# A change to a kernel

A Trainium2 kernel in Tile. Each change is traced through the code before it is run; then its result is given, and at the end why.

## The inputs

From the reference program:

~~~python
D_MODEL = 1024
BATCH = 1
SEQ = 512
DEPTH = 2
DN_ALPHA = (2.0 * DEPTH) ** 0.25
DN_BETA = (8.0 * DEPTH) ** -0.25
LN_EPS = 1e-5
A_HEAD_DIM = 64
A_HEADS = (D_MODEL // 2) // A_HEAD_DIM
A_KV_HEADS = 2
IDX_HEADS = 4
IDX_DIM = 64
TOPK_MAX = 256
Q_BLOCK = 128
REL_BUCKETS = 32
REL_MAX_DIST = 128
B_HEADS = 4
B_VAL_DIM = (D_MODEL // 2) // B_HEADS
B_KEY_DIM = B_VAL_DIM // 2
GATE_RANK = 16
GATE_TAU = 16.0
GLA_CHUNK = 64
C_GROUP = 16
C_GROUPS = D_MODEL // C_GROUP
C_STATE = 64
MOE_GROUPS = 4
MOE_EXPERTS = 4
MOE_HIDDEN = 512
MOE_TOPK = 2
N_EVEN = (DEPTH + 1) // 2
N_ODD = DEPTH // 2
AB_SPLITS = (A_HEADS * A_HEAD_DIM, A_KV_HEADS * A_HEAD_DIM, A_KV_HEADS * A_HEAD_DIM,
             IDX_HEADS * IDX_DIM, IDX_DIM, IDX_HEADS,
             B_HEADS * B_KEY_DIM, B_HEADS * B_KEY_DIM, B_HEADS * B_VAL_DIM, GATE_RANK,
             B_HEADS * B_VAL_DIM)
AB_PROJ = 2644
AB_OUT = A_HEADS * A_HEAD_DIM + B_HEADS * B_VAL_DIM
~~~

The reference program's inputs, by name, type and shape:

~~~text
x: float32 [1, 512, 1024]
rel_bias: float32 [32, 8]
ab_w_in: float32 [1, 1024, 2644]
gla_gate_w2: float32 [1, 16, 256]
gla_gate_b: float32 [1, 256]
gla_norm_g: float32 [1, 512]
ab_w_out: float32 [1, 1024, 1024]
s5_w_in: float32 [1, 1024, 1024]
s5_lam_re: float32 [1, 64, 64]
s5_lam_im: float32 [1, 64, 64]
s5_log_dt: float32 [1, 64]
s5_b_re: float32 [1, 64, 64, 16]
s5_b_im: float32 [1, 64, 64, 16]
s5_c_re: float32 [1, 64, 16, 64]
s5_c_im: float32 [1, 64, 16, 64]
s5_d: float32 [1, 1024]
s5_glu_w1: float32 [1, 1024, 1024]
s5_glu_w2: float32 [1, 1024, 1024]
s5_w_out: float32 [1, 1024, 1024]
ln_mix_g: float32 [2, 1024]
ln_mix_b: float32 [2, 1024]
ln_ffn_g: float32 [2, 1024]
ln_ffn_b: float32 [2, 1024]
moe_r_coarse: float32 [2, 1024, 4]
moe_rb_coarse: float32 [2, 4]
moe_r_fine: float32 [2, 4, 1024, 4]
moe_rb_fine: float32 [2, 4, 4]
moe_w_gate: float32 [2, 4, 4, 1024, 512]
moe_w_up: float32 [2, 4, 4, 1024, 512]
moe_w_down: float32 [2, 4, 4, 512, 1024]
~~~

## The kernel

This version passes the check below. Parts that the changes do not touch are left out, as marked.

~~~python
import math
from contextlib import ExitStack
import concourse.bass as bass
import concourse.tile as tile
from concourse import mybir
from concourse._compat import with_exitstack
from concourse.masks import make_identity
F32 = mybir.dt.float32
F32R = mybir.dt.float32r
BF16 = mybir.dt.bfloat16
I32 = mybir.dt.int32
U8 = mybir.dt.uint8
AF = mybir.ActivationFunctionType
OP = mybir.AluOpType
# ... lines 15 to 17 left out
P = 128
D = 1024
KO = D // P
L = 512
NT = L // P
# ... lines 23 to 25 left out
SCORE_TAKEN = -3.4e38
# ... lines 27 to 35 left out
class Ctx:
    def __init__(self, tc, ctx):
# ... lines 38 to 64 left out
        self.before = k.tile([P, P], BF16, name="before")
        nc.gpsimd.affine_select(out=self.before, in_=self.ones, compare_op=OP.is_gt, fill=0.0, base=0,
                                pattern=[[1, P]], channel_multiplier=-1)
        self.n = 0
    def scope(self, es, name, bufs=1, side=None):
        return es.enter_context(self.tc.tile_pool(name=name, bufs=bufs, side=side or "left"))
# ... lines 71 to 86 left out
def rsqrt_eps(c, pool, out, var, n):
# ... lines 88 to 92 left out
    v.tensor_scalar(y, t.bitcast(I32), -0.5, 1597463007.0, op0=OP.mult, op1=OP.add)
    v.tensor_scalar_mul(h, t, -0.5)
    y = y.bitcast(F32)
    for i in range(3):
# ... lines 97 to 101 left out
        v.scalar_tensor_tensor(out if i == 2 else y, t, 1.5, y, op0=OP.add, op1=OP.mult)
# ... lines 103 to 113 left out
def normalize(eng, z, stats, g_bc, b_bc, out, view=lambda t: t):
    eng.scalar_tensor_tensor(z, z, stats[0], g_bc, op0=OP.subtract, op1=OP.mult)
    eng.scalar_tensor_tensor(out, view(z), stats[1], view(b_bc), op0=OP.mult, op1=OP.add)
# ... lines 117 to 123 left out
def even_mixer(c, x, w_in, rel_bias, gate_w2, gate_b, norm_g, w_out, ln_g, ln_b, rt, step):
    nc, tc = c.nc, c.tc
    acc = c.acc
    ab_s, a_s, i_s, d_s, v_s, o_s, b_s = (ExitStack() for _ in range(7))
    n_s = ExitStack()
    ngc = c.scope(n_s, "m_n").tile([P, 4], F32, name="ngc")
    ab = c.scope(ab_s, "m_ab")
# ... lines 131 to 141 left out
        for tb in range(NT):
# ... lines 143 to 150 left out
    lmask = ab.tile([P, P], F32, name="lmask")
    for t, fill in ((cmask, SCORE_MASK), (lmask, LOGIT_MASK)):
        nc.gpsimd.memset(t, 0.0)
        nc.gpsimd.affine_select(out=t, in_=t, compare_op=OP.is_ge, fill=fill, base=0,
                                pattern=[[-1, P]], channel_multiplier=1)
    gmask = ab.tile([P, P], I32, name="gmask")
    gm_f = pi.tile([P, P], F32, name="gm_f")
    nc.gpsimd.memset(gm_f, 1.0)
    nc.gpsimd.affine_select(out=gm_f, in_=gm_f, compare_op=OP.is_ge, fill=0.0, base=0,
# ... lines 160 to 167 left out
    far = ab.tile([P, 8], F32, name="far")
    nc.scalar.dma_start(far, bcast_row(rel_bias[31]))
    nc.gpsimd.tensor_scalar_mul(far, far, 8.0)
    w2 = pi.tile([P, 256], F32, name="w2")
    nc.scalar.dma_start(w2[64:80], gate_w2)
    gb = ab.tile([P, 2], F32, name="gb")
    with nc.allow_non_contiguous_dma(reason="768 values"):
        nc.scalar.dma_start(gb, gate_b.rearrange("(j p) -> p j", p=P))
        nc.scalar.dma_start(ngc, norm_g.rearrange("(j p) -> p j", p=P))
    rrow = pi.tile([8, 384], F32, name="rrow")
    nc.gpsimd.tensor_copy(rrow[:, 255:384], rb_row[:, 0:1].to_broadcast([8, 129]))
    n0 = 1
    while n0 < 256:
# ... lines 181 to 184 left out
        nc.gpsimd.tensor_copy(rrow[:, 256 - n1:256 - n0], rb_row[:, b:b + 1].to_broadcast([8, n1 - n0]))
        n0 = n1
    rr_d = c.dram.tile([8, P, 384], F32, name="rr_d")
    nc.gpsimd.dma_start(rr_d, rrow[:, None, :].to_broadcast([8, P, 384]))
# ... lines 189 to 210 left out
            c.mm3(ps, (xh[:, k, s], xl[:, k, s]), [t[:, k] for t in w], k == 0, k == KO - 1)
        return ps
    def turned(src, rows_=P):
        ps = c.psum().rearrange("p (t n) -> p t n", t=NT)
        for tb in range(NT):
            nc.tensor.transpose(ps[:, tb], src[:, tb * P:(tb + 1) * P], c.ident)
        return ps
    iq = pi.tile([P, 2, L], F32, name="iq")
    ikx = pi.tile([P, L], F32, name="ikx")
    ik2 = pi.tile([P, L], F32, name="ik2")
    vT = pi.tile([P, L], F32, name="vT")
    v_tm = ab.tile([P, NT, P], F32, name="v_tm")
    iw = ab.tile([P, NT, 4], F32, name="iw")
    aq = [ab.tile([P, 4, L], F32R, name=f"aq{i}") for i in "hl"]
    ak = [ab.tile([P, L], F32R, name=f"ak{i}") for i in "hl"]
    sel = [lmask] + [ab.tile([P, (tb + 1) * P], F32, name=f"sc{tb}") for tb in range(1, NT)]
    def scores(tb):
        n, sc = (tb + 1) * P, sel[tb]
        for h in range(4):
            ps = c.psum()
            q = slice((h % 2) * 64, (h % 2) * 64 + 64)
            nc.tensor.matmul(ps[:, :n], iq[q, h // 2, tb * P:(tb + 1) * P], (ik2 if h % 2 else ikx)[q, :n],
                             start=True, stop=True)
            r = pi.tile([P, 512], F32, tag="relu", name=f"relu{tb}{h}", bufs=2)
            nc.scalar.activation(r[:, :n], ps[:, :n], AF.Relu)
            if h == 0:
                nc.vector.tensor_scalar_mul(sc, r[:, :n], iw[:, tb, 0:1])
            else:
                nc.vector.scalar_tensor_tensor(sc, r[:, :n], iw[:, tb, h:h + 1], sc,
# ... lines 240 to 252 stand in the diff
        for _ in range(nbest):
            next(best, None)
        step(nstep)
    S = acc.rearrange("p t d -> p (t d)").rearrange("p (j k n) -> p j k n", j=2, k=8)
    def states(ch):
        tb, r = ch // 2, slice((ch % 2) * 64, (ch % 2) * 64 + 64)
        ps = c.psum()
        for j in range(2):
            nc.tensor.matmul(ps[:, j * 256:(j + 1) * 256], ke_tm[r, tb, j * P:(j + 1) * P],
                             bv[r, tb, j * 256:(j + 1) * 256], start=True, stop=True)
        for j in range(2):
            for s in range(2):
                k = slice(s * 64, s * 64 + 64)
                e = slice(s * P, (s + 1) * P)
                nc.vector.scalar_tensor_tensor(
                    S[k, j, ch + 1, e], S[k, j, ch, e], decay[k, j, ch:ch + 1],
                    ps[k, j * 256 + s * P:j * 256 + (s + 1) * P], op0=OP.mult, op1=OP.add)
    cv = lambda t: t.rearrange("p (c j) -> p c j", j=64)
    with tc.manual_schedule(engines={nc.tensor.engine, nc.vector.engine, nc.scalar.engine}):
        step(2)
        for tb in range(NT):
            def put(b0, ps, tb=tb):
                s = (slice(None), slice(b0, b0 + 4), slice(tb * P, (tb + 1) * P))
                c.split(xh[s], xl[s], ps)
            transpose_tiles(c, acc[:, tb], put)
        w = unit("wiq", (columns(0, 128), raw_i[:, :, 0:128]), (columns(128, 256), raw_i[:, :, 128:256]))
        step(2)
        ps = project(w, 0)
        nc.scalar.copy(iq[:, 0], ps)
        w_ik = unit("wik", (columns(0, 64), raw_i[:, :, 256:320]),
                    (lambda t: t[:, :, 64:96].rearrange("p k (a b) -> p k a b", a=2),
                     raw_bg[:, :, None, :].to_broadcast([P, KO, 2, 16])),
                    (lambda t: t[:, :, 96:128].rearrange("p k (a b) -> p k a b", a=8),
                     raw_i[:, :, None, 320:324].to_broadcast([P, KO, 8, 4])),
                    (columns(128, 256), raw_i[:, :, 324:452]))
        step(2)
        ps = project(w, 1)
        nc.scalar.copy(iq[:, 1], ps)
        raw_a = load((512, 640), (1092, 1348))
        step(2)
        ps = project(w_ik, 0)
        nc.scalar.copy(ikx, ps)
        nc.sync.dma_start(ik2[64:128], ikx[0:64])
        w_q = unit("wq0", queries(0, 0), queries(1, P))
        step(2)
        ps = project(w_ik, 1)
        nc.scalar.copy(vT, ps)
        nc.scalar.activation(iw, turned(ikx)[:, :, 96:100], AF.Copy, scale=1.0 / 16.0)
        pz = []
        for j in range(2):
            pz.append(c.psum())
            nc.tensor.matmul(pz[j], w2[64:80, j * P:(j + 1) * P], ikx[64:80], start=True, stop=True)
        scores(1)
        step(1)
        ps = project(w_q, 0)
        c.split(aq[0][:, 0], aq[1][:, 0], ps)
        nc.scalar.copy(v_tm, turned(vT))
# ... lines 310 to 316 stand in the diff
        i_s.close()
        pd = c.scope(d_s, "m_d")
        qd = pd.tile([P, 2, L], F32, name="qd")
        ki = pd.tile([P, 2, L], F32, name="ki")
        ke_tm = pd.tile([P, NT, 256], F32, name="ke_tm")
        decay = pd.tile([P, 2, 8], F32, name="decay")
        z, a, e = ([acc[:, i, j * L:(j + 1) * L] for j in range(2)] for i in range(3))
        reset = acc[:, 3, 0:L]
        nc.gpsimd.memset(reset, 1.0)
        nc.gpsimd.memset(cv(reset)[:, :, 0:1], 0.0)
# ... lines 327 to 339 stand in the diff
            nc.scalar.activation(a[j], a[j], AF.Ln, bias=1.0)
# ... lines 341 to 347 stand in the diff
        raw_v = load((1604, 2116))
        for j in range(2):
            nc.scalar.activation(e[j], a[j], AF.Exp, scale=1.0 / 16.0)
            nc.vector.tensor_copy(decay[:, j], cv(e[j])[:, :, 63])
# ... lines 352 to 376 stand in the diff
        for i in range(4):
            if nxt[i]:
                ws.append(unit(nxt[i][0], (columns(0, 256), nxt[i][1])))
            hs = slice((i % 2) * 256, (i % 2) * 256 + 256)
            for tb in range(NT):
                ps = rows(ws[i], tb)
                if i == 0 and tb < 2:
                    nc.scalar.copy(ke_tm[:, :, tb * P:(tb + 1) * P], turned(z[tb]))
                    if tb == 1:
                        nc.gpsimd.memset(S, 0.0)
                if pv is None:
                    pv = c.scope(v_s, "m_v")
                    bv = pv.tile([P, NT, 512], F32, name="bv")
                    gs = pv.tile([P, NT, 512], F32, name="gs")
                if i < 2:
                    nc.scalar.copy(bv[:, tb, hs], ps)
                else:
# ... lines 394 to 400 stand in the diff
        ol = po_.tile([P, KO, L], F32R, name="ol")
        pb_ = c.scope(b_s, "m_b", side="right")
        toep = pb_.tile([P, 8, 256], F32, name="toep")
        nc.sync.dma_start(toep, bass.AP(tensor=rr_d.tensor, offset=rr_d.offset + 127,
                                        ap=[[383, P], [P * 384, 8], [1, 256]]))
        scb = [pb_.tile([P, P], F32, name=f"scb{i}") for i in range(4)]
        for t in scb:
            nc.gpsimd.memset(t, 0.0)
        class Block:
            def __init__(self, tb):
                t = lambda nm, *s: pb_.tile([P, *s], F32, tag=nm, name=f"{nm}{tb}", bufs=2)
                self.tb, self.ts, self.n = tb, slice(tb * P, (tb + 1) * P), (tb + 1) * P
                self.rsum, self.rmin, self.rinv = t("rsum", 8), t("rmin", 8), t("rinv", 8)
                self.po, self.lt, self.pt = None, {}, {}
            def bias(self, h):
                tb, n = self.tb, self.n
                bm = self.lt[h] = pb_.tile([P, 512], F32, tag="lt", name=f"lt{tb}{h}", bufs=6)
# ... lines 418 to 424 stand in the diff
                ps = c.psum()
                c.mm3(ps[:, :n], [t[q, j, self.ts] for t in aq], [t[q, :n] for t in ak], True, True)
                lt, m = self.lt[h], self.rmin[:, h:h + 1]
                nc.vector.tensor_tensor_reduce(out=lt[:, :n], in0=ps[:, :n], in1=lt[:, :n], op0=OP.add,
                                               op1=OP.min, scale=-0.125, scalar=3.0e38, accum_out=m)
                nc.scalar.activation(lt[:, :n], lt[:, :n], AF.Exp, scale=-1.0, bias=m,
                                     accum_out=self.rsum[:, h:h + 1])
            def turn(self, h):
                pt = self.pt[h] = pb_.tile([P, NT, P], F32, tag="pt", name=f"pt{self.tb}{h}", bufs=3)
                def put(b0, ps):
                    if h % 2:
                        nc.vector.tensor_copy(pt[:, :ps.shape[1]], ps)
                    else:
                        nc.scalar.copy(pt[:, :ps.shape[1]], ps)
                transpose_tiles(c, self.lt[h][:, :self.n], put, nblk=self.tb + 1)
            def values(self, h):
                if self.po is None:
                    self.po = c.psum()
                for b in range(self.tb + 1):
                    nc.tensor.matmul(self.po[:, h * 64:(h + 1) * 64], self.pt[h][:, b],
                                     v_tm[:, b, (h // 4) * 64:(h // 4 + 1) * 64], start=(b == 0), stop=(b == self.tb))
            def scale(self):
                o = self.o = pb_.tile([P, 512], F32, tag="o", name=f"o{self.tb}")
                nc.vector.reciprocal(self.rinv, self.rsum)
                nc.vector.tensor_mul(o.rearrange("p (h d) -> p h d", h=8),
                                     self.po.rearrange("p (h d) -> p h d", h=8),
                                     self.rinv[:, :, None].to_broadcast([P, 8, 64]))
            def finish(self):
                transpose_tiles(c, self.o, lambda b0, ps: c.split(
                    oh[:, 0:4, self.ts], ol[:, 0:4, self.ts], ps), nblk=4)
        def linear():
            mv = pb_.tile([P, NT, 4, 2], F32, name="gmv")
            rs = pb_.tile([P, 4 * NT], F32, name="grs")
            for tb in range(NT):
                ts, pb = slice(tb * P, (tb + 1) * P), c.psum()
                for i in range(5):
# ... lines 461 to 476 left out
                    yield
# ... lines 478 to 481 left out
                yield
# ... lines 483 to 485 left out
            yield
            mv = mv.rearrange("p t h s -> p (t h) s")
            rsqrt_eps(c, pb_, rs, mv[:, :, 1], 4 * NT)
            yield
            for tb in range(NT):
                for h in range(4):
                    o, i = bv[:, tb, h * P:(h + 1) * P], 4 * tb + h
                    nc.vector.tensor_scalar(o, o, mv[:, i, 0:1], rs[:, i:i + 1], op0=OP.subtract, op1=OP.mult)
                nc.vector.tensor_mul(bv[:, tb], bv[:, tb], gs[:, tb])
                yield
                s = (slice(None), slice(4, 8), slice(tb * P, (tb + 1) * P))
                transpose_tiles(c, bv[:, tb], lambda b0, ps: c.split(oh[s], ol[s], ps), nblk=4)
                yield
# ... lines 499 to 503 left out
        for i in range(-2, len(todo) + 6):
            tb, h = at(i + 2)
            if h is not None:
                if h == 0 and tb:
                    blocks.append(Block(tb))
                blocks[tb].bias(h)
# ... lines 510 to 516 left out
            if h is not None:
                blocks[tb].turn(h)
# ... lines 519 to 527 left out
            fill(1, 1)
        for _ in linear:
# ... lines 530 to 535 left out
        raw, hs = c.raw(KO * 512).rearrange("p (k n) -> p k n", k=KO), slice(half * 512, half * 512 + 512)
        nc.sync.dma_start(raw, w_out.rearrange("(ko p) n -> p ko n", p=P)[:, :, hs])
        for k in range(4):
            nc.scalar.activation(raw[:, 4 + k], raw[:, 4 + k], AF.Copy, scale=ngc[:, k:k + 1])
        return raw
    out_projection(c, oh, ol, load_out, ln_g, ln_b, rt, step)
    o_s.close()
    n_s.close()
def by_k(t):
    return t.rearrange("q (p k) -> q k p", k=KO)
class Router:
    def __init__(self, c, es, ln_g, ln_b, r_coarse, rb_coarse, r_fine, rb_fine, name):
        self.c, self.name = c, name
        nc = c.nc
        self.pool = pool = c.scope(es, name)
        self.R = pool.tile([P, KO, 2, 20], F32, name=name + "R")
        self.rb = pool.tile([P, 20], F32, name=name + "rb")
        self.gb = pool.tile([P, 2, KO], F32, name=name + "gb")
        R = self.R[:, :, 0]
        with nc.allow_non_contiguous_dma(reason="router columns"):
            nc.gpsimd.dma_start(R[:, :, 0:4], r_coarse.rearrange("(p k) g -> p k g", p=P))
            for g in range(4):
                nc.gpsimd.dma_start(R[:, :, 4 + 4 * g:8 + 4 * g], r_fine[g].rearrange("(p k) e -> p k e", p=P))
            nc.gpsimd.dma_start(self.rb[:, 0:4], bcast_row(rb_coarse))
            nc.gpsimd.dma_start(self.rb[:, 4:20], bcast_row(rb_fine.rearrange("g e -> (g e)")))
            for i, v in enumerate((ln_g, ln_b)):
                nc.gpsimd.dma_start(self.gb[:, i], v.rearrange("(p k) -> p k", p=P))
        self.rg = pool.tile([P, 20], F32, name=name + "rg")
        self.lg = pool.tile([P, NT, 20], F32, name=name + "lg")
        self.h_d = c.dram.tile([L, D], F32, name=name + "h_d")
# ... lines 566 to 572 stand in the diff
                             start=(k == 0), stop=(k == KO - 1))
        nc.vector.tensor_copy(self.rg, ps[:, 0:20])
        nc.vector.tensor_add(self.rb, self.rb, ps[:, 20:40])
    def turn(self, tb, pool):
        c, nc = self.c, self.c.nc
        zT = pool.tile([P, KO, P], F32, tag="zT", name=f"{self.name}zT{tb}", bufs=2)
        z = by_k(c.acc[:, tb])
        for b0 in (0, 4):
            ps = c.psum().rearrange("p (b t) -> p b t", b=4)
            for b in range(4):
                nc.tensor.transpose(ps[:, b], z[:, b0 + b], c.ident)
            nc.scalar.copy(zT[:, b0:b0 + 4], ps)
        return zT
    def logits(self, tb, zT, stats, pool):
        c, nc = self.c, self.c.nc
        t = pool.tile([P, 21], F32, tag="lgt", name=f"{self.name}lgt{tb}", bufs=2)
        nc.vector.scalar_tensor_tensor(t[:, 20:21], stats[0], -1.0, stats[1], op0=OP.mult, op1=OP.mult)
        nc.vector.scalar_tensor_tensor(t[:, :20], self.rg, t[:, 20:21], self.rb, op0=OP.mult, op1=OP.add)
        ps = c.psum()
        for k in range(KO):
            nc.tensor.matmul(ps[:, :20], zT[:, k], self.R[:, k, 0], start=(k == 0), stop=(k == KO - 1))
        nc.vector.scalar_tensor_tensor(self.lg[:, tb], ps[:, :20], stats[1], t[:, :20], op0=OP.mult, op1=OP.add)
    def norm(self, tb, stats, g_bc, b_bc, pool):
        c, nc = self.c, self.c.nc
        z = c.acc[:, tb]
        h = pool.tile([P, D], F32, tag="ln_h", name=f"{self.name}h{tb}", bufs=2)
        h_k = h.rearrange("p (k q) -> p k q", k=KO)
        if tb < NT - 1:
            normalize(nc.vector, z, stats, g_bc, b_bc, h_k, by_k)
        else:
            nc.gpsimd.tensor_scalar(z, z, stats[0], stats[1], op0=OP.subtract, op1=OP.mult)
# ... lines 604 to 607 left out
    def first_max(self, v, out, m, tmp):
        nc, w = self.c.nc, self.c.w4
        nc.vector.tensor_reduce(m, v, axis=AX.X, op=OP.max)
        nc.vector.tensor_tensor(tmp, v, m[:, :, None].to_broadcast([P, NT, 4]), op=OP.is_equal)
        nc.vector.tensor_mul(tmp, tmp, w)
        nc.vector.tensor_reduce(self.mw, tmp, axis=AX.X, op=OP.max)
        nc.vector.tensor_tensor(out, tmp, self.mw[:, :, None].to_broadcast([P, NT, 4]), op=OP.is_equal)
    def route(self):
# ... lines 616 to 624 left out
        fm, rp, m8 = t("fm", NT, 16), t("rp", NT, 16), t("m8", NT, 8)
        v.tensor_scalar(ohg, ohg, -1.0, 3.0e38, op0=OP.add, op1=OP.mult)
        by_g = lambda x: x.rearrange("p t (g e) -> p t g e", g=4)
        v.tensor_tensor(by_g(fm), by_g(lf), ohg[:, :, :, None].to_broadcast([P, NT, 4, 4]), op=OP.add)
        for tb in range(NT):
            v.max(m8[:, tb], fm[:, tb])
        v.tensor_copy(key[:, :, 0:2], m8[:, :, 0:2])
        for tb in range(NT):
            v.match_replace(rp[:, tb], in_to_replace=key[:, tb], in_values=fm[:, tb], imm_value=3.3e38)
        s16, g16 = t("sel", NT, 16, dt=BF16), t("gate", NT, 16)
        v.tensor_scalar(s16, rp, 3.2e38, None, op0=OP.is_gt)
        eg, gw, w2 = t("eg", NT, 4), t("gw", NT), t("w2", NT)
        v.tensor_sub(g16, fm, m8[:, :, 0:1].to_broadcast([P, NT, 16]))
        v.tensor_sub(eg, gl, gm[:, :, None].to_broadcast([P, NT, 4]))
        v.tensor_sub(w2, m8[:, :, 1], m8[:, :, 0])
# ... lines 640 to 642 left out
        for tb in range(NT):
# ... lines 644 to 649 left out
        v.scalar_tensor_tensor(self.pos, ps[:, :NT], -9999.0, s16, op0=OP.add, op1=OP.mult)
        v.tensor_scalar_add(self.pos, self.pos, 9999.0)
        self.tok = t("tok", NT, 2, dt=BF16)
        nc.gpsimd.tensor_copy(self.tok[:, :, 0], c.pid[:, 0].to_broadcast([P, NT]))
        for tb in range(NT):
# ... lines 655 to 657 left out
        def weights():
            v.tensor_reduce(gw, eg, axis=AX.X, op=OP.add)
            v.scalar_tensor_tensor(gw, w2, 1.0, gw, op0=OP.add, op1=OP.mult)
            v.reciprocal(gw, gw)
            v.tensor_mul(g16, g16, s16)
            v.tensor_mul(g16, g16, gw[:, :, None].to_broadcast([P, NT, 16]))
# ... lines 664 to 678 left out
    def one_hot(self, pos, name):
        d = self.pool.tile([P, NT, P], BF16, tag="onehot", name=name, bufs=2)
        self.c.nc.vector.tensor_tensor(d, self.c.slot_i[:, None, :].to_broadcast([P, NT, P]),
                                       pos[:, :, None].to_broadcast([P, NT, P]), op=OP.is_equal)
# ... lines 683 to 690 left out
    def read_tokens(self, ds, idx, idxf):
# ... lines 692 to 695 left out
        nc.vector.scalar_tensor_tensor(idxf, q[:, :, 0], 4096.0, q[:, :, 1], op0=OP.add, op1=OP.add)
        nc.vector.tensor_copy(idx, idxf)
    def read_gates(self, ds, auxs, gcol):
        self.c.nc.vector.tensor_reduce(gcol, self.column_sums(ds, lambda e, tb: auxs[e][:, tb], 3),
                                       axis=AX.X, op=OP.add)
class Experts:
    def __init__(self, c, es, rt, weights, name):
        self.c, self.rt, self.w, self.name = c, rt, weights, name
# ... lines 704 to 723 left out
    def gather(self, n, idx):
        x = self.xe[n % 2]
        self.c.nc.gpsimd.indirect_dma_start(
            out=x, out_offset=None, in_=self.rt.h_d[:, :],
            in_offset=bass.IndirectOffsetOnAxis(ap=idx, axis=0), bounds_check=L - 1, oob_is_err=False)
        return x
    def turn(self, name, x):
# ... lines 731 to 757 left out
    def rows(self, name, py, idxf, gcol):
# ... lines 759 to 762 left out
        for half in range(2):
            hs = slice(half * 512, (half + 1) * 512)
            nc.scalar.activation(yh[:, hs], py[half], AF.Copy, scale=gcol)
            nc.vector.scalar_tensor_tensor(yl[:, hs], py[half], gcol, yh[:, hs].bitcast(F32),
                                           op0=OP.mult, op1=OP.subtract)
# ... lines 768 to 779 left out
    def beyond(self):
        c, nc, tc, rt, n = self.c, self.c.nc, self.c.tc, self.rt, self.name
        pool = rt.pool
        most = nc.values_load(rt.most[0:1, 0:1], min_val=0, max_val=L)
# ... lines 784 to 788 left out
        with tc.If(most > P):
            with tc.For_i(0, 16, 1) as e:
                nc.vector.tensor_copy(pos, rt.pos[:, :, bass.ds(e, 1)].rearrange("p t o -> p (t o)"))
                nc.vector.tensor_copy(aux, rt.aux[:, :, bass.ds(e, 1), :].rearrange("p t o n -> p t (o n)"))
                ws = [w.rearrange("g e a b -> (g e) a b")[bass.ds(e, 1)].rearrange("o a b -> (o a) b")
                      for w in self.w]
                for r in range(1, NT):
                    nc.vector.tensor_scalar_add(pos, pos, -float(P))
                    ds = [rt.one_hot(pos, f"{n}bd{r}")]
                    rt.read_tokens(ds, idx, idxf)
                    rt.read_gates(ds, [aux], gcol)
                    x = self.turn(f"{n}b{r}", self.gather(r, idx))
# ... lines 801 to 813 left out
    def run(self):
        c, rt, n = self.c, self.rt, self.name
# ... lines 816 to 822 left out
        def gather(e):
            return self.gather(e, rt.idx[:, e:e + 1])
        load(0)
        with c.tc.manual_schedule(engines={c.nc.tensor.engine, c.nc.scalar.engine, c.nc.vector.engine}):
            rt.route()
            tokens, gates = rt.slots(0, 2)
# ... lines 829 to 831 left out
            rt.weights()
            gates()
            x = self.turn(f"{n}0", xs[0])
            for i in range(1, 4):
                split(0, i)
            for e in range(16):
# ... lines 838 to 845 left out
                more = rt.slots(e + 2, 2) if e < 14 and e % 2 == 0 else ()
# ... lines 847 to 852 left out
                if e + 1 < 16:
                    x = self.turn(f"{n}{e + 1}", xs[e + 1])
# ... lines 855 to 867 left out
                ys[e] = self.rows(f"{n}{e}", py, rt.idxf[:, e:e + 1], rt.gcol[:, e:e + 1])
# ... lines 869 to 876 left out
def exp_parts(nc, pool, x, n, name):
    v = nc.vector
    t = lambda nm, dt=F32: pool.tile([P, n], dt, tag="exp_" + nm, name=f"{name}_{nm}")
# ... lines 880 to 882 left out
    v.tensor_scalar(k, x, 1.0 / math.log(2.0), 12582912.0, op0=OP.mult, op1=OP.add)
    v.tensor_scalar_add(k, k, -12582912.0)
    yield
    ln2 = float.fromhex("0x1.62ep-1")
    for part in (ln2, math.log(2.0) - ln2):
        v.scalar_tensor_tensor(x, k, -part, x, op0=OP.mult, op1=OP.add)
    v.tensor_scalar_mul(q, x, 1.0 / 5040.0)
    yield
    for d in (720.0, 120.0, 24.0, 6.0, 2.0, 1.0):
        v.scalar_tensor_tensor(q, q, 1.0 / d, x, op0=OP.add, op1=OP.mult)
    v.tensor_scalar(two, k, 127.0, 8388608.0, op0=OP.add, op1=OP.mult)
# ... lines 894 to 896 left out
def s5_setup(c, lam_re, lam_im, log_dt, b_re, b_im, c_re, c_im, d_skip, store):
    nc = c.nc
    v, gp = nc.vector, nc.gpsimd
    with ExitStack() as es:
        pool = c.scope(es, "su")
        t = lambda nm, *s, **k: pool.tile([P, *s], F32, name="su_" + nm, **k)
        q = {}
        for nm, src in (("lr", lam_re), ("li", lam_im), ("dt", log_dt)):
            row = pool.tile([32, P], F32, tag="row", name="su_row" + nm)
            if nm == "dt":
                two = pool.tile([32, 2], F32, name="su_two")
                nc.scalar.dma_start(two, src.rearrange("(j g) -> j g", g=2))
                v.tensor_copy(row.rearrange("j (g p) -> j g p", g=2), two[:, :, None].to_broadcast([32, 2, 64]))
            else:
                nc.scalar.dma_start(row, src.rearrange("(j g) p -> j (g p)", g=2))
            ps = c.psum()
            nc.tensor.transpose(ps[:, :32], row, c.ident[:32, :32])
            q[nm] = t(nm, 32)
            v.tensor_copy(q[nm], ps[:, :32])
        lr, li, dt = q["lr"], q["li"], q["dt"]
        dcol = pool.tile([32, 32], F32, name="su_d")
        with nc.allow_non_contiguous_dma(reason="1024 values"):
            nc.scalar.dma_start(dcol, d_skip.rearrange("(j r) -> r j", r=32))
        eye = pool.tile([32, 2, 16], F32, name="su_eye")
        v.tensor_copy(eye, c.ident[0:32, 0:32].rearrange("p (g c) -> p g c", g=2))
        v.tensor_add(eye[:, 0], eye[:, 0], eye[:, 1])
        yield
        tmp = {e: [t(f"tmp{i}{n}", 256) for i in range(2)] for e, n in ((v, "v"), (gp, "g"))}
        def cmul(eng, out, a, b, conj=False):
            n, dims = math.prod(out[0].shape[1:]), "xyz"[:len(out[0].shape) - 1]
# ... lines 927 to 938 stand in the diff
        x, th, mag, r8, nr = t("x", 32), t("th", 32), t("mag", 32), t("r8", 32), t("nr", 32)
        v.tensor_mul(x, lr, dt)
        v.tensor_mul(th, li, dt)
        two_k, e1 = yield from exp_parts(nc, pool, x, 32, "su_emg")
        v.scalar_tensor_tensor(mag, e1, 1.0, two_k, op0=OP.add, op1=OP.mult)
        v.tensor_mul(r8, mag, mag)
        v.tensor_mul(r8, r8, r8)
        v.tensor_mul(r8, r8, r8)
        yield
        n, k = t("n", 32), t("k", 32)
        v.tensor_scalar(n, th, 1.0 / TWO_PI, 12582912.0, op0=OP.mult, op1=OP.add)
        v.tensor_scalar_add(n, n, -12582912.0)
        for cc in (C1, C2, C3):
            v.scalar_tensor_tensor(th, n, -cc, th, op0=OP.mult, op1=OP.add)
        v.tensor_scalar(th, th, 3.1415925, -3.1415925, op0=OP.min, op1=OP.max)
        u, w = t("u", 2, 32), t("w", 2, 32)
        yield
        nc.scalar.activation(u[:, 1], th, AF.Sin)
        nc.scalar.activation(k, th, AF.Sin, scale=0.5)
        yield
        v.tensor_mul(k, k, k)
        v.tensor_scalar_mul(k, k, 2.0)
        v.tensor_scalar(u[:, 0], k, -1.0, 1.0, op0=OP.mult, op1=OP.add)
        v.tensor_mul(e1, e1, two_k)
        v.tensor_scalar_add(two_k, two_k, -1.0)
        v.tensor_add(e1, e1, two_k)
        v.tensor_mul(k, k, mag)
        v.tensor_sub(nr, e1, k)
        yield
# ... lines 968 to 973 left out
        while m < 8:
            cmul(v, [PW[:, i, m + 1:2 * m + 1] for i in range(2)], [PW[:, i, 1:m + 1] for i in range(2)],
                 [PW[:, i, m:m + 1].to_broadcast([P, m, 32]) for i in range(2)])
            m *= 2
            yield
# ... lines 979 to 981 left out
        yield
        cmul(v, [EL[:, i, 1] for i in range(2)], [u[:, i] for i in range(2)], [u[:, i] for i in range(2)])
        for T in (EL, EH):
# ... lines 985 to 989 left out
            while m < 8:
                cmul(v, [T[:, i, m + 1:2 * m + 1] for i in range(2)], [T[:, i, 1:m + 1] for i in range(2)],
                     [T[:, i, m:m + 1].to_broadcast([P, m, 32]) for i in range(2)])
                m *= 2
                yield
# ... lines 995 to 999 left out
        yield
# ... lines 1001 to 1005 left out
        v.tensor_mul(k, nr, li)
        v.tensor_sub(x, x, k)
        v.tensor_mul(cf[:, 1], x, den)
        yield
        Bz = [t(f"Bz{i}", 2, 2, 2, 16) for i in range(2)]
        for x in Bz:
            gp.memset(x, 0.0)
        K = pool.tile([32, 2, 15, 16], F32, name="su_K")
        gp.memset(K, 0.0)
        kd = c.dram.tile([NB, 32, 4, 240], F32, name="kd")
        def load(b):
            B, cr = t(f"B{b}", 2, 4, 16, tag="B"), t(f"cr{b}", 2, 2, 64, tag="cr")
            for i in range(2):
                nc.sync.dma_start(B[:, i], (b_re, b_im)[i][8 * b:8 * b + 8].rearrange("(j g) p c -> (g p) j c", g=2))
                src = (c_re, c_im)[i][8 * b:8 * b + 8].rearrange("g c p -> (g c) p")
                nc.sync.dma_start(cr[:, i], bass.AP(tensor=src.tensor, offset=src.offset, ap=[
                    list(src.ap[0]), [0, 2], list(src.ap[1])]))
            return B, cr
        def columns(b, i, n):
            return lambda first, half: store[b][:, first:first + i * 4 * n].rearrange(
                "p (i j n) -> p i j n", i=i, j=4)[:, :, 2 * half:2 * half + 2]
        loaded, late = load(0), []
        yield
        for b in range(NB):
            B, cr = loaded
            Bb, C = (t(f"{nm}{b}", 2, 4, 16, tag=nm) for nm in ("Bb", "C"))
            j4 = slice(4 * b, 4 * b + 4)
            cmul(gp, [Bb[:, i] for i in range(2)], [B[:, i] for i in range(2)],
                 [cf[:, i, j4, None].to_broadcast([P, 4, 16]) for i in range(2)])
            ps = c.psum().rearrange("p (i j g c) -> p i j g c", i=4, j=4, g=2)
# ... lines 1036 to 1041 stand in the diff
            if b + 1 < NB:
                loaded = load(b + 1)
            for half in range(2):
                js, jl = slice(4 * b + 2 * half, 4 * b + 2 * half + 2), slice(2 * half, 2 * half + 2)
                nm = f"{b}{half}"
                over = lambda X, i: X[:, i, jl, None, :].to_broadcast([P, 2, 8, 16])
                power = lambda i, first: PW[:, i, first:first + 8, js].rearrange("p s j -> p j s")[
                    :, :, :, None].to_broadcast([P, 2, 8, 16])
                bp = t("bp" + nm, 2, 2, 8, 16, tag="bp", bufs=2)
                cmul(gp, [bp[:, i] for i in range(2)], [over(Bb, i) for i in range(2)],
                     [power(i, 1) for i in range(2)])
                bz = Bz[half]
                for i in range(2):
                    for g in range(2):
                        r = slice(g * 64, g * 64 + 64)
                        gp.tensor_copy(bz[r, i, :, g], Bb[r, i, jl])
                yield
                for x in late:
                    x()
                    yield
                cw = t("cw" + nm, 2, 2, 8, 16, tag="cw")
                cmul(gp if b % 2 else v, [cw[:, i] for i in range(2)], [over(C, i) for i in range(2)],
                     [power(i, 0) for i in range(2)], conj=True)
                yield
                er = t("er" + nm, 3, 2, 64, tag="er")
                e_low = lambda i: EL[:, i, 1:9, js].rearrange("p s j -> p j s")[:, :, None, :].to_broadcast([P, 2, 8, 8])
                e_high = lambda i: EH[:, i, 0:8, js].rearrange("p s j -> p j s")[:, :, :, None].to_broadcast([P, 2, 8, 8])
                gp.tensor_copy(er[:, 2], r8[:, js, None].to_broadcast([P, 2, 64]))
                gp.memset(er[:, 2, :, 0:1], 0.0)
                cmul(v, [er[:, i].rearrange("p j (h l) -> p j h l", h=8) for i in range(2)],
                     [e_low(i) for i in range(2)], [e_high(i) for i in range(2)])
                def turn(b=b, half=half, bp=bp, cw=cw, er=er, nm=nm):
                    o1 = t("o1" + nm, 2, 2, P, tag="o1")
                    transpose_tiles(c, bp.rearrange("p i j s c -> p (i j s c)"),
                                    lambda b0, ps: nc.scalar.copy(o1.rearrange("p i j n -> p (i j) n"), ps), nblk=4)
                    nc.sync.dma_start(columns(b, 2, P)(0, half), o1)
                    nc.sync.dma_start(columns(b, 2, P)(1024, half), cw.rearrange("p i j s c -> p i j (s c)"))
                    nc.sync.dma_start(columns(b, 3, 64)(3072, half), er)
                def taps(b=b, half=half, bz=bz, cw=cw):
                    for j in range(2):
                        ps = c.psum()
                        for i in range(2):
# ... lines 1084 to 1089 stand in the diff
                    nc.sync.dma_start(kd[b, :, 2 * half:2 * half + 2], K.rearrange("p j s c -> p j (s c)"))
                    if half:
                        rows = kd[b].rearrange("(g c) j n -> g c j n", g=2)
                        for g in range(2):
                            dst = store[b][:, 2048:3072].rearrange("(s c) (j g n) -> g s c j n", s=8, j=4, g=2)[g]
# ... lines 1095 to 1101 stand in the diff
def s5_mixer(c, xT, x_done, w_in, store, glu_w1, glu_w2, w_out, ln_g, ln_b, rt):
    nc = c.nc
    xh, xl = xT
    c_s = ExitStack()
    def wsplit(pool, name, n, bufs=2):
        h = pool.tile([P, KO, n], F32R, tag="wh", name=name + "_h", bufs=bufs)
        l = pool.tile([P, KO, n], F32R, tag="wl", name=name + "_l", bufs=bufs)
        return h, l
    def load(w, lo, hi):
        t = c.raw(KO * (hi - lo)).rearrange("p (k n) -> p k n", k=KO)
        nc.sync.dma_start(t, w.rearrange("(k p) n -> p k n", p=P)[:, :, lo:hi])
        return t
    def load_cg(w, lo, hi):
        t = c.raw(KO * (hi - lo)).rearrange("p (k n) -> p k n", k=KO)
        for k in range(KO):
            nc.sync.dma_start(t[:, k], w[k * P:(k + 1) * P, lo:hi].rearrange("(g c) n -> c g n", c=16))
        return t
    pg = c.scope(c_s, "s_g")
    gh = pg.tile([P, KO, L], F32R, name="gh")
    gl = pg.tile([P, KO, L], F32R, name="gl")
    with ExitStack() as es:
        pool = c.scope(es, "s_a")
        u_d = c.dram.tile([NB, 8, P, 64], F32, name="u_d")
        y_d = c.dram.tile([NB, 8, P, 64], F32, name="y_d")
        t = lambda nm, b, *s, bufs=1: pool.tile([P, *s], F32, tag=nm, name=f"s_{nm}{b}", bufs=bufs)
        wv = {}
        def block_in(b):
            if b % 4 == 0:
                wv["raw"] = load(w_in, b * P, (b + 4) * P)
            if b % 2 == 0:
# ... lines 1132 to 1143 left out
        def block_mid(b):
# ... lines 1145 to 1160 left out
            eb = e[:, None, :].to_broadcast([P, 2, 256])
            def rotate(V, sign, out):
# ... lines 1163 to 1165 left out
                for i in range(2):
                    nc.vector.tensor_tensor(out[:, i], A[:, i], B[:, i], op=OP.add if i == sign else OP.subtract)
            rotate(V, 0, A)
            for i in range(2):
                nc.vector.tensor_tensor_scan(Z[:, i], r8, A[:, i], 0.0, op0=OP.mult, op1=OP.add)
# ... lines 1171 to 1192 left out
    rt.prepare()
# ... lines 1194 to 1220 left out
    out_projection(c, zh, zl, load_out, ln_g, ln_b, rt)
    z_s.close()
def out_projection(c, oh, ol, load, ln_g, ln_b, rt, step=lambda n: None):
    nc, acc = c.nc, c.acc
    with ExitStack() as es:
# ... lines 1226 to 1231 left out
        for half in range(2):
# ... lines 1233 to 1237 left out
        def project(tb, half):
# ... lines 1239 to 1243 left out
            nc.vector.scalar_tensor_tensor(zs, zs, ALPHA, ps, op0=OP.mult, op1=OP.add)
        with c.tc.manual_schedule(engines={nc.tensor.engine, nc.vector.engine}):
            for tb in range(NT + 1):
                if tb < NT:
                    project(tb, 0)
                if tb:
                    zT = rt.turn(tb - 1, pc)
                    rt.norm(tb - 1, stats, lng, lnb, pc)
                if tb < NT:
                    project(tb, 1)
                if tb:
                    rt.logits(tb - 1, zT, stats, pc)
# ... lines 1256 to 1259 left out
def trunk(ctx: ExitStack, tc: tile.TileContext, x, rel_bias, ab_w_in, gla_gate_w2, gla_gate_b, gla_norm_g,
# ... lines 1261 to 1266 left out
    def moe(layer, mixer):
        with ExitStack() as es:
            rt = Router(c, es, ln_mix_g[layer], ln_mix_b[layer], moe_r_coarse[layer], moe_rb_coarse[layer],
                        moe_r_fine[layer], moe_rb_fine[layer], f"r{layer}")
            mixer(rt)
            with ExitStack() as es2:
                Experts(c, es2, rt, (moe_w_gate[layer], moe_w_up[layer], moe_w_down[layer]), f"e{layer}").run()
# ... lines 1274 to 1279 left out
    def first(rt):
        setup = s5_setup(c, s5_lam_re[0], s5_lam_im[0], s5_log_dt[0], s5_b_re[0], s5_b_im[0], s5_c_re[0],
                         s5_c_im[0], s5_d[0], store)
        def step(n):
            for _ in range(n):
                next(setup, None)
        step(1)
        even_mixer(c, x[0], ab_w_in[0], rel_bias, gla_gate_w2[0], gla_gate_b[0], gla_norm_g[0], ab_w_out[0],
                   ln_mix_g[0], ln_mix_b[0], rt, step)
        for _ in setup:
# ... lines 1290 to 1298 left out
        for tb in range(NT):
# ... lines 1300 to 1304 left out
    moe(1, lambda rt: s5_mixer(c, (xh, xl), x_s.close, s5_w_in[0], store, s5_glu_w1[0], s5_glu_w2[0],
                                 s5_w_out[0], ln_mix_g[1], ln_mix_b[1], rt))
# ... lines 1307 to 1309 left out
        for tb in range(NT):
# ... lines 1311 to 1336 left out
~~~

## The check

Each version is built for the chip and then run in the instruction-level simulator with its race detector on. The run must end, and the outputs must be finite and agree with the reference within bounds. A version can fail by a data race, a semaphore race, a deadlock, NaN or inf, wrong values, a read of memory that it has not written, or a refusal by the build. The simulator fills memory that was never written with NaN and refuses most reads of bytes that still belong to an earlier tile. Tile gives a tile its slot at its first write; tiles of one tag take their slots in the order in which the code first writes them, while other ready work may be reordered; a deadlock over slots is found when the kernel is built.

## Change 1, to the kernel above

~~~diff
--- before.py
+++ after.py
@@ -240,13 +240,14 @@
                                                op0=OP.mult, op1=OP.add)
         nc.vector.tensor_add(sc[:, n - P:], sc[:, n - P:], cmask)
     def best():
-        for tb in range(1, NT):
-            sc = sel[tb]
-            m8 = ab.tile([P, 8], F32, tag="m8", name=f"m8_{tb}", bufs=2)
-            for _ in range(16):
-                nc.vector.max(m8, sc)
-                nc.vector.match_replace(sc, in_to_replace=m8, in_values=sc, imm_value=SCORE_TAKEN)
-                yield
+        m8 = ab.tile([P, NT, 8], F32, name="m8")
+        for _ in range(16):
+            for tb in range(1, NT):
+                nc.vector.max(m8[:, tb], sel[tb])
+            for tb in range(1, NT):
+                nc.vector.match_replace(sel[tb], in_to_replace=m8[:, tb], in_values=sel[tb], imm_value=SCORE_TAKEN)
+            yield
+        for sc in sel[1:]:
             nc.vector.tensor_scalar(sc, sc, -3.39e38, LOGIT_MASK, op0=OP.is_gt, op1=OP.mult)
     best = best()
     def fill(nbest, nstep=0):
@@ -310,7 +311,7 @@
         scores(2)
         w_r = unit("wq1", queries(2, 0), queries(3, P))
         raw_b = load((1348, 1604))
-        fill(2)
+        fill(0, 3)
         ps = project(w_q, 1)
         c.split(aq[0][:, 1], aq[1][:, 1], ps)
         scores(3)
@@ -327,13 +328,14 @@
         for j in range(2):
             nc.vector.tensor_scalar_add(z[j], pz[j], gb[:, j:j + 1])
             nc.scalar.activation(a[j], z[j], AF.Abs)
-        fill(2)
+        fill(0, 3)
         ps = project(w_r, 0)
+        rt.prepare()
         for j in range(2):
             nc.scalar.activation(a[j], a[j], AF.Exp, scale=-1.0)
         c.split(aq[0][:, 2], aq[1][:, 2], ps)
         w_a = unit("wak", (columns(0, 256), raw_a[:, :, 0:256]))
-        fill(2)
+        fill(1, 1)
         ps = project(w_r, 1)
         c.split(aq[0][:, 3], aq[1][:, 3], ps)
         for j in range(2):
@@ -341,7 +343,7 @@
             nc.vector.scalar_tensor_tensor(z[j], z[j], 0.0, a[j], op0=OP.min, op1=OP.subtract)
         for j in range(2):
             nc.vector.tensor_tensor_scan(a[j], reset, z[j], 0.0, op0=OP.mult, op1=OP.add)
-        fill(2, 1)
+        fill(1, 1)
         ps = project(w_a, 0)
         c.split(ak[0], ak[1], ps)
         w_b = unit("wbq", (columns(0, P), raw_a[:, :, 256:384]), (columns(P, 256), raw_b[:, :, 0:P]))
@@ -352,25 +354,24 @@
             nc.vector.tensor_sub(cv(z[j]), cv(a[j])[:, :, 63:64].to_broadcast([P, 8, 64]), cv(a[j]))
             nc.scalar.activation(a[j], a[j], AF.Exp, scale=-1.0 / 16.0)
             nc.scalar.activation(z[j], z[j], AF.Exp, scale=1.0 / 16.0)
-        fill(2, 1)
+        fill(1, 1)
         ps = project(w_a, 1)
         nc.vector.scalar_tensor_tensor(qd[:, 0], ps, 0.125, e[0], op0=OP.mult, op1=OP.mult)
         w_k = unit("wbk", (columns(0, P), raw_b[:, :, P:]))
         raw_g = load((2132, 2644))
-        fill(2, 1)
+        fill(1, 1)
         def keys(j, ps):
             nc.vector.tensor_mul(ki[:, j], ps, a[j])
             nc.vector.tensor_mul(z[j], ps, z[j])
         ps = project(w_b, 0)
         nc.vector.scalar_tensor_tensor(qd[:, 1], ps, 0.125, e[1], op0=OP.mult, op1=OP.mult)
-        fill(2, 1)
+        fill(1, 1)
         ps = project(w_b, 1)
         keys(0, ps)
         w_v0 = unit("wv0", (columns(0, 256), raw_v[:, :, 0:256]))
-        fill(2, 1)
+        fill(1, 1)
         ps = project(w_k, 0)
         keys(1, ps)
-        rt.prepare()
         ws = [w_v0]
         nxt = [("wv1", raw_v[:, :, 256:]), ("wg0", raw_g[:, :, 0:256]), ("wg1", raw_g[:, :, 256:]), None]
         pv = None
@@ -394,7 +395,7 @@
                     nc.scalar.activation(gs[:, tb, hs], ps, AF.Silu)
                     if 4 * i + tb < 15:
                         states(4 * i + tb - 8)
-                fill(1 + (tb % 2), tb % 2)
+                fill(0 if tb == 3 else 1, 2 if tb == 3 else 0)
         a_s.close()
         po_ = c.scope(o_s, "m_o", side="right")
         oh = po_.tile([P, KO, L], F32R, name="oh")
@@ -418,7 +419,7 @@
                 near = min(n, 256)
                 nc.gpsimd.tensor_add(bm[:, n - near:n], sel[tb][:, n - near:n], toep[:, h, 256 - near:])
                 if n > near:
-                    nc.gpsimd.tensor_scalar_add(bm[:, :n - near], sel[tb][:, :n - near], far[:, h:h + 1])
+                    nc.scalar.activation(bm[:, :n - near], sel[tb][:, :n - near], AF.Identity, bias=far[:, h:h + 1])
             def logits(self, h):
                 n, j, g = self.n, h % 4, h // 4
                 q = slice(g * 64, g * 64 + 64)
@@ -566,7 +567,7 @@
     def prepare(self):
         c, nc, R = self.c, self.c.nc, self.R[:, :, 0]
         for i in (1, 0):
-            nc.vector.tensor_mul(self.R[:, :, i], R, self.gb[:, i, :, None].to_broadcast([P, KO, 20]))
+            nc.gpsimd.tensor_mul(self.R[:, :, i], R, self.gb[:, i, :, None].to_broadcast([P, KO, 20]))
         ps = c.psum()
         for k in range(KO):
             nc.tensor.matmul(ps[:, 0:40], c.ones32, self.R[:, k].rearrange("p i n -> p (i n)"),
@@ -927,12 +928,12 @@
             view = lambda f: f[:, :n].rearrange(
                 f"p ({' '.join(dims)}) -> p {' '.join(dims)}", **dict(zip(dims, out[0].shape[1:])))
             t0, t1 = (view(x) for x in tmp[eng])
-            eng.tensor_mul(t0, a[0], b[0])
-            eng.tensor_mul(t1, a[1], b[1])
-            eng.tensor_tensor(out[0], t0, t1, op=OP.add if conj else OP.subtract)
-            eng.tensor_mul(t0, a[0], b[1])
+            eng.tensor_mul(out[0], a[0], b[0])
+            eng.tensor_mul(t0, a[1], b[1])
+            eng.tensor_mul(out[1], a[0], b[1])
             eng.tensor_mul(t1, a[1], b[0])
-            eng.tensor_tensor(out[1], t1, t0, op=OP.subtract if conj else OP.add)
+            eng.tensor_tensor(out[0], out[0], t0, op=OP.add if conj else OP.subtract)
+            eng.tensor_tensor(out[1], t1, out[1], op=OP.subtract if conj else OP.add)
         v.tensor_scalar_min(lr, lr, -1e-4)
         two_k, e1 = yield from exp_parts(nc, pool, dt, 32, "su_edt")
         v.scalar_tensor_tensor(dt, e1, 1.0, two_k, op0=OP.add, op1=OP.mult)
@@ -1036,6 +1037,8 @@
             for i in range(2):
                 nc.tensor.transpose(ps[:, i].rearrange("p j g c -> p (j g c)"),
                                     cr[:, i].rearrange("p a b -> p (a b)"), c.ident)
+            yield
+            for i in range(2):
                 for g in range(2):
                     r = slice(g * 64, g * 64 + 64)
                     v.tensor_scalar_mul(C[r, i], ps[r, i, :, g], -1.0 if i else 1.0)
@@ -1084,6 +1087,8 @@
                             nc.tensor.matmul(ps[0:32, :P], bz[:, i, j].rearrange("p g c -> p (g c)"),
                                              cw[:, i, j].rearrange("p s c -> p (s c)"), start=(i == 0), stop=(i == 1))
                         nc.scalar.copy(K[:, j, 7:15].rearrange("p s c -> p (s c)"), ps[0:32, :P])
+                def skip(b=b, half=half):
+                    for j in range(2):
                         jj = 4 * b + 2 * half + j
                         v.scalar_tensor_tensor(K[:, j, 7], eye[:, 0], dcol[:, jj:jj + 1], K[:, j, 7],
                                                op0=OP.mult, op1=OP.add)
@@ -1095,7 +1100,7 @@
                             src = bass.AP(tensor=rows.tensor, offset=rows[g].offset,
                                           ap=[[16, 8], *[list(x) for x in rows[g].ap[:-1]], [1, P]])
                             nc.sync.dma_start(dst, src)
-                late = [turn, taps]
+                late = [turn, taps, skip]
                 yield
         for x in late:
             x()
~~~

### Trace

1. The diff in order.
 - `best`: one `m8` `[P, NT, 8]` in `ab` replaces the two-slot tag "m8". It now has 16 rounds over tb 1..3, and all final conversions come last.
 - `fill` counts change at the projections and in the `rows` loop.
 - `rt.prepare()` moves up to just after `project(w_r, 0)`. Its `tensor_mul` goes to GpSimd (`R`, `gb`, `rb`, `rg`, one bank).
 - `bias`: the far part of `bm` moves from GpSimd to a ScalarE Identity with `bias=far`.
 - `cmul`: partial products go straight into `out`.
 - `s5_setup`: a `yield` falls between the transposes into `ps` and the copies into `C`.
 - `taps` is split into `taps` and `skip`, and `late` has three entries.

2. Does `best` touch `sel` before the scores are there? Round one reads sel[1], sel[2] and sel[3]. The fill between `scores(2)` and `scores(3)` is `fill(0, 3)`, so it makes no `next(best)`. The next one is also `fill(0, 3)`. The first `fill(1, 1)` follows `w_a = unit("wak", ...)`, after `scores(3)` and its `cmask` add. All three buffers have been written by then.

3. Does `best` finish before attention reads `sel`? The generator needs 16 calls for the rounds and a 17th for `tensor_scalar(sc, sc, -3.39e38, LOGIT_MASK, ...)`. Calls of one each come after wak, the scan, the exponentials, `raw_g`, `qd[:, 1]` and `wv0`: six. The loop adds one for tb 0, 1 and 2 in each of four i: twelve. The total is 18. Call 17 is the eleventh in the loop, at i=3, tb=1, ahead of every `Block.bias`. Call 18 gets `None`.

4. Are the selected sets the same? In one round `max` writes `m8[:, 1]`, `m8[:, 2]` and `m8[:, 3]` from separate sources. Then each `match_replace` uses its own row on its own buffer. Sixteen rounds of 8 make 128 removals per block, as in the old 16 turns per tb. `m8[:, 0]` is neither written nor read. The read of `m8` after its write is on one engine, where the Trainium skill says VectorE does not make a read-after-write safe without a semaphore. Tile tracks that dependency and emits the wait. Growth is 64 bytes.

5. `cmul` aliasing: could `out` overlap `a` or `b`? New order: `out[0]=a0*b0`, `t0=a1*b1`, `out[1]=a0*b1`, `t1=a1*b0`, then the two combinations.
 - Power table, m=1: writes slot 2, reads slot 1. m=2: writes 3..4, reads 1..2. m=4: writes 5..8, reads 1..4. These are disjoint.
 - `EL[:, i, 1]` from `u`, `Bb` from `B` and `cf`, `bp` from `Bb` and `PW`, `cw` from `C` and `PW`, and `er` from `EL` and `EH` are all different tiles.
 - Some calls may lie in left-out lines. The old body also wrote `out[0]` before reading `a[0]` for `a[0]*b[1]`, so an ordinary in-place call would already have been wrong there.

6. `cmul` signs. Conjugate: out0 = a0b0 + a1b1, and out1 = t1 − out1 = a1b0 − a0b1, which is the old `t1 - t0`. Otherwise out0 = a0b0 − a1b1 and out1 = a1b0 + a0b1. Same values. The final ops are in place at identical element positions, and all operands are SBUF, so GpSimd may run them. `t0` and `t1` are still both written before use.

7. The new `yield` holds a PSUM bank across mixer work. Can that starve the bank pool? In the `rows` loop steps come only at tb==3. For i=2, eight tiles lie between two steps: four from `rows` and four from `states`. If slots were a strict ring of eight, the ninth tile would wait for the held one. The passing kernel tests this: `pz[0]` and `pz[1]` live from before `scores(1)` through three `scores` calls (twelve tiles) and several projections, and are read later. `self.po` likewise spans the logits and turns of several heads. Slots therefore come from a free pool, and one more held bank merely reduces the free number. Long holders together are `po`, `pb` in `linear` and this `ps`, far from eight. PSUM has 8 banks, as the Trainium skill states. The pool's own size is in left-out lines.

8. Does the suspended generator keep its data? `ps`, `C`, `cr` and `Bb` are locals. `load(b + 1)`, which reuses the "cr" and "B" slots, still follows the copies out of `ps`. The `for x in late` runs after that. The old C's readers, the `cw` products of block b−1, were traced before the new C is written. No slot is awaited by an instruction placed ahead of its last reader.

9. `skip` after `taps`. `taps` writes `K[:, j, 7:15]` for both j. After a yield, `skip` adds `eye*dcol` to `K[:, j, 7]` and then starts the DMA to `kd`. The next `taps` comes a half later, and Tile orders its write behind that DMA's read of `K`. Defaults `b=b, half=half` bind the right half, and `jj` is computed inside `skip`. The one-slot tags "cw" and "er" are renewed only after all of `late` has run. For the last half, the trailing loop `for x in late: x()` covers `skip`.

10. Extra yields: 8 for the transposes and 16 for `skip` (NB is 8 by `8 * b` over 64 groups). Extra steps: about 7. The setup therefore ends later, and `for _ in setup:` after `even_mixer` drains what remains, before `s5_mixer` reads `store`.

11. `rt.prepare()` earlier: are `R`, `gb` and `rb` loaded? Their DMAs are in `Router.__init__`, before `mixer(rt)`. GpSimd multiplies `R[:, :, 1]` first, then `R[:, :, 0]` in place, so the raw `R` is read before it is scaled. PSUM is left to TensorE and VectorE, which matters because the Trainium skill says GpSimd cannot reach it. `project(w_r, 0)`'s bank stays live over `prepare`; that is two banks.

12. The ScalarE Identity: `out = in + far`, with `far` already multiplied by 8 by GpSimd and `[P, 1]` per partition. It occurs for tb 2 and 3, on columns `:n-256`, disjoint from GpSimd's near part. ScalarE's order is now fixed while it may wait for an "lt" slot. Bias runs two items ahead, with six slots. The item six earlier is item i−4. Its `turn` position is in left-out lines, but its release needs PE transposes and earlier exponentials, which do not sit behind this Identity when the lag is three or less. The printed lines show no cycle.

13. Weighing. The riskiest new access is `v.tensor_scalar_mul(C[r, i], ps[r, i, :, g], ...)` after the yield. The long life of `pz` in the same pool closes it. The ScalarE slot wait is the remaining unknown. The forecast is that the version passes.

Verdict before the run: it passes the check (chance of passing: 86 in 100).

### Result

The version passed the check.

## Why change 1 passed

A near version read memory that it had not written, or went out of bounds:

~~~text
RuntimeError: Attempt to read data for sbuf tensor sc3_237 (id: 56) accessed memory that's uninitialized
~~~

From that version to this one:

~~~diff
--- before.py
+++ after.py
@@ -312,5 +312,5 @@
         w_r = unit("wq1", queries(2, 0), queries(3, P))
         raw_b = load((1348, 1604))
-        fill(2)
+        fill(0, 3)
         ps = project(w_q, 1)
         c.split(aq[0][:, 1], aq[1][:, 1], ps)
@@ -329,5 +329,5 @@
             nc.vector.tensor_scalar_add(z[j], pz[j], gb[:, j:j + 1])
             nc.scalar.activation(a[j], z[j], AF.Abs)
-        fill(2)
+        fill(0, 3)
         ps = project(w_r, 0)
         rt.prepare()
@@ -336,5 +336,5 @@
         c.split(aq[0][:, 2], aq[1][:, 2], ps)
         w_a = unit("wak", (columns(0, 256), raw_a[:, :, 0:256]))
-        fill(2)
+        fill(1, 1)
         ps = project(w_r, 1)
         c.split(aq[0][:, 3], aq[1][:, 3], ps)
@@ -344,5 +344,5 @@
         for j in range(2):
             nc.vector.tensor_tensor_scan(a[j], reset, z[j], 0.0, op0=OP.mult, op1=OP.add)
-        fill(2, 1)
+        fill(1, 1)
         ps = project(w_a, 0)
         c.split(ak[0], ak[1], ps)
@@ -355,10 +355,10 @@
             nc.scalar.activation(a[j], a[j], AF.Exp, scale=-1.0 / 16.0)
             nc.scalar.activation(z[j], z[j], AF.Exp, scale=1.0 / 16.0)
-        fill(2, 1)
+        fill(1, 1)
         ps = project(w_a, 1)
         nc.vector.scalar_tensor_tensor(qd[:, 0], ps, 0.125, e[0], op0=OP.mult, op1=OP.mult)
         w_k = unit("wbk", (columns(0, P), raw_b[:, :, P:]))
         raw_g = load((2132, 2644))
-        fill(2, 1)
+        fill(1, 1)
         def keys(j, ps):
             nc.vector.tensor_mul(ki[:, j], ps, a[j])
@@ -366,9 +366,9 @@
         ps = project(w_b, 0)
         nc.vector.scalar_tensor_tensor(qd[:, 1], ps, 0.125, e[1], op0=OP.mult, op1=OP.mult)
-        fill(2, 1)
+        fill(1, 1)
         ps = project(w_b, 1)
         keys(0, ps)
         w_v0 = unit("wv0", (columns(0, 256), raw_v[:, :, 0:256]))
-        fill(2, 1)
+        fill(1, 1)
         ps = project(w_k, 0)
         keys(1, ps)
@@ -396,5 +396,5 @@
                     if 4 * i + tb < 15:
                         states(4 * i + tb - 8)
-                fill(1 + (tb % 2), tb % 2)
+                fill(0 if tb == 3 else 1, 2 if tb == 3 else 0)
         a_s.close()
         po_ = c.scope(o_s, "m_o", side="right")
@@ -420,5 +420,5 @@
                 nc.gpsimd.tensor_add(bm[:, n - near:n], sel[tb][:, n - near:n], toep[:, h, 256 - near:])
                 if n > near:
-                    nc.gpsimd.tensor_scalar_add(bm[:, :n - near], sel[tb][:, :n - near], far[:, h:h + 1])
+                    nc.scalar.activation(bm[:, :n - near], sel[tb][:, :n - near], AF.Identity, bias=far[:, h:h + 1])
             def logits(self, h):
                 n, j, g = self.n, h % 4, h // 4
~~~

The easiest place to break is the new order of `best`. Its first round now runs `nc.vector.max(m8[:, tb], sel[tb])` for tb 1, 2 and 3, so the first `next(best)` reads the whole of `sel[3]`, which `scores(3)` has to write first. The line that keeps it right is `fill(0, 3)` between `raw_b = load((1348, 1604))` and `project(w_q, 1)`: it advances the setup and leaves `best` alone. The first `next(best)` then comes at `fill(1, 1)` after `w_a`, past `scores(3)`.

The near version kept `fill(2)` there, ahead of `scores(3)`. The message names `sc3`, the name that `sel` gives its tb=3 tile. The reader is not named; it is likely round one's `max`. The old loop stayed on tb=1 for its first 16 calls, so in the earlier passing kernel the same `fill(2)` reached only `sel[1]`, already scored.

The conversions need call 17. Six calls precede the `rows` loop and it makes twelve, so `best` ends in time.

The deciding rule, that a read needs an earlier write, comes from the checker's message; the order comes from the code. The pass settles the simulator only.

On a chip. No chip run of this version is shown, and a pass in the simulator leaves that open.

The trace in hindsight. The forecast was right. Step 2 decided it: it placed the first `next(best)` after `scores(3)`, exactly what the near version lacked. Step 3's counts hold: six plus twelve is 18, with call 17 at i=3, tb=1. Step 4's 64 bytes and step 10's seven extra steps (20 against 13) also recount. One count is false: step 10's "16 for `skip`" should be 15. The loop over `late` yields 15 extra times, as `late` is empty at first, and the trailing loop does not yield: its `x()` is line 1101, and `def s5_mixer` follows it directly. The conclusion of step 10 does not change. Step 7's pool size and step 12's `turn` lag rested on left-out lines; the pass settles both doubts for this build and simulator. Step 13 ranked the `ps` held over a yield as riskiest, though `sel[3]` was nearer to failing.

To carry over. When a generator's loops are swapped so that its first step reads every buffer, find the first call that advances it and check that the last buffer's writer is traced before that call.
